# Ordering of the PSUM transpose buffer between the vector, scalar and tensor engines in the expert phase

A Trainium2 kernel in raw Bass, reviewed for correctness before it was run.

## The reference

~~~python
import jax, jax.numpy as jnp
from jax import lax
import numpy as np
D_MODEL = 1024
BATCH = 1
SEQ = 1024
DEPTH = 1
DEC_BATCH = 8
DEC_SEQ = 4
PAST_LEN = 8192
PAGE_SIZE = 128
D_MIX = D_MODEL
D_POOL = D_MIX // 2
POOL_WINDOWS = (2, 4, 8, 16)
POOL_GROUP = D_POOL // len(POOL_WINDOWS)
POOL_STATE = max(POOL_WINDOWS) - 1
D_CONV = D_MIX - D_POOL
CONV_WIDTH = 31
CONV_STATE = CONV_WIDTH - 1
D_IN = D_POOL + 2 * D_CONV
D_PLE = 256
N_KEYS = 128
N_EXPERTS = N_KEYS * N_KEYS
PEER_HEADS = 8
PEER_TOPK = 16
D_KEY = 256
D_HALF = D_KEY // 2
TOK_BLOCK = 128
EPS = 1e-6
kernel_name = 'hymba_pool_conformer_peer_decoder_step'
def rmsnorm(x, g):
    xf = x.astype(jnp.float32)
    y = xf * lax.rsqrt(jnp.mean(xf * xf, axis=-1, keepdims=True) + EPS)
    return (y * g.astype(jnp.float32)).astype(x.dtype)
def layernorm(x, g, b):
    xf = x.astype(jnp.float32)
    mu = jnp.mean(xf, axis=-1, keepdims=True)
    var = jnp.mean(jnp.square(xf - mu), axis=-1, keepdims=True)
    y = (xf - mu) * lax.rsqrt(var + EPS)
    return (y * g.astype(jnp.float32) + b.astype(jnp.float32)).astype(x.dtype)
def pool_mixer(a, prefix, pos0, w_pool, pool_scale):
    T = a.shape[1]
    full = jnp.concatenate([prefix, a], axis=1)
    c = jnp.cumsum(full.astype(jnp.float32), axis=1)
    c = jnp.pad(c, ((0, 0), (1, 0), (0, 0)))
    pos = pos0 + jnp.arange(T)
    P = POOL_STATE
    outs = []
    for g, w in enumerate(POOL_WINDOWS):
        sl = slice(g * POOL_GROUP, (g + 1) * POOL_GROUP)
        win_sum = c[:, P + 1:P + 1 + T, sl] - c[:, P + 1 - w:P + 1 - w + T, sl]
        cnt = jnp.minimum(pos + 1, w).astype(jnp.float32)[None, :, None]
        y = win_sum / cnt - a[:, :, sl].astype(jnp.float32)
        outs.append(jnp.einsum('btc,cd->btd', y.astype(a.dtype), w_pool[g]))
    y = jnp.concatenate(outs, axis=-1) * pool_scale
    return y, full[:, -POOL_STATE:]
def conv_module(z, prefix, w_dw, b_dw, ln_g, ln_b):
    val, gt = z[..., :D_CONV], z[..., D_CONV:]
    u = val * jax.nn.sigmoid(gt)
    full = jnp.concatenate([prefix, u], axis=1)
    y = lax.conv_general_dilated(full, w_dw[:, None, :], window_strides=(1,), padding='VALID',
                                 dimension_numbers=('NWC', 'WIO', 'NWC'),
                                 feature_group_count=D_CONV) + b_dw
    y = jax.nn.silu(layernorm(y, ln_g, ln_b))
    return y, full[:, -CONV_STATE:]
def peer(x, w_q, sub_keys, u_tab, v_tab):
    B, T, D = x.shape
    n = B * T
    xt = jnp.pad(x.reshape(n, D), ((0, (-n) % TOK_BLOCK), (0, 0)))
    xb = xt.reshape(-1, TOK_BLOCK, D)
    def block(xk):
        q = (xk @ w_q).reshape(TOK_BLOCK, PEER_HEADS, 2, D_HALF)
        s = jnp.einsum('thpc,hpkc->thpk', q, sub_keys).astype(jnp.float32)
        sv, si = lax.top_k(s, PEER_TOPK)
        cand = (sv[:, :, 0, :, None] + sv[:, :, 1, None, :]).reshape(TOK_BLOCK, PEER_HEADS, -1)
        cand_idx = (si[:, :, 0, :, None] * N_KEYS + si[:, :, 1, None, :]).reshape(TOK_BLOCK, PEER_HEADS, -1)
        top_s, top_j = lax.top_k(cand, PEER_TOPK)
        eidx = jnp.take_along_axis(cand_idx, top_j, axis=-1)
        gate = jax.nn.softmax(top_s, axis=-1)
        u = u_tab[eidx]
        v = v_tab[eidx]
        h = jax.nn.gelu(jnp.einsum('td,thkd->thk', xk, u).astype(jnp.float32))
        coef = (gate * h).astype(xk.dtype)
        return jnp.einsum('thk,thkd->td', coef, v)
    out = lax.map(block, xb).reshape(-1, D)[:n]
    return out.reshape(B, T, D)
def layer(h, p, pool_prefix, conv_prefix, pos0, g_mix, w_in, w_pool, pool_scale, w_dw, b_dw, ln_g, ln_b,
          w_out, g_ffn, w_q, sub_keys, u_tab, v_tab, g_ple, w_ple_gate, w_ple_proj):
    xn = rmsnorm(h, g_mix)
    z = jnp.einsum('btd,de->bte', xn, w_in)
    ya, new_pool = pool_mixer(z[..., :D_POOL], pool_prefix, pos0, w_pool, pool_scale)
    yb, new_conv = conv_module(z[..., D_POOL:], conv_prefix, w_dw, b_dw, ln_g, ln_b)
    h = h + jnp.einsum('btc,cd->btd', jnp.concatenate([ya, yb], axis=-1), w_out)
    h = h + peer(rmsnorm(h, g_ffn), w_q, sub_keys, u_tab, v_tab)
    gate = jax.nn.sigmoid(jnp.einsum('btd,de->bte', rmsnorm(h, g_ple), w_ple_gate))
    h = h + jnp.einsum('btp,pd->btd', p, w_ple_proj) * gate
    return h, new_pool, new_conv
def setup_inputs(seed: int = 0) -> dict:
    key = jax.random.key(seed)
    ks = jax.random.split(key, 32)
    nrm = lambda k, shape, s: jax.random.normal(k, shape, jnp.float32) * s
    gain = lambda k, shape: 1.0 + 0.05 * jax.random.normal(k, shape, jnp.float32)
    return {
        'x_prompt': nrm(ks[0], (BATCH, SEQ, D_MODEL), 1.0),
        'x_sample': nrm(ks[1], (DEC_BATCH, DEC_SEQ, D_MODEL), 1.0),
        'state_pool': nrm(ks[2], (DEPTH, DEC_BATCH, POOL_STATE, D_POOL), 1.0),
        'state_conv': nrm(ks[3], (DEPTH, DEC_BATCH, CONV_STATE, D_CONV), 0.5),
        'p_prompt': nrm(ks[4], (DEPTH, BATCH, SEQ, D_PLE), 1.0),
        'p_sample': nrm(ks[5], (DEPTH, DEC_BATCH, DEC_SEQ, D_PLE), 1.0),
        'g_mix': gain(ks[6], (DEPTH, D_MODEL)),
        'w_in': nrm(ks[7], (DEPTH, D_MODEL, D_IN), D_MODEL ** -0.5),
        'w_pool': nrm(ks[8], (DEPTH, len(POOL_WINDOWS), POOL_GROUP, POOL_GROUP), POOL_GROUP ** -0.5),
        'pool_scale': gain(ks[9], (DEPTH, D_POOL)),
        'w_dw': nrm(ks[10], (DEPTH, CONV_WIDTH, D_CONV), CONV_WIDTH ** -0.5),
        'b_dw': nrm(ks[11], (DEPTH, D_CONV), 0.02),
        'ln_g': gain(ks[12], (DEPTH, D_CONV)),
        'ln_b': nrm(ks[13], (DEPTH, D_CONV), 0.02),
        'w_out': nrm(ks[14], (DEPTH, D_MIX, D_MODEL), D_MIX ** -0.5),
        'g_ffn': gain(ks[15], (DEPTH, D_MODEL)),
        'w_q': nrm(ks[16], (DEPTH, D_MODEL, PEER_HEADS * D_KEY), D_MODEL ** -0.5),
        'sub_keys': nrm(ks[17], (DEPTH, PEER_HEADS, 2, N_KEYS, D_HALF), D_HALF ** -0.5),
        'u_tab': nrm(ks[18], (DEPTH, N_EXPERTS, D_MODEL), D_MODEL ** -0.5),
        'v_tab': nrm(ks[19], (DEPTH, N_EXPERTS, D_MODEL), 0.5),
        'g_ple': gain(ks[20], (DEPTH, D_MODEL)),
        'w_ple_gate': nrm(ks[21], (DEPTH, D_MODEL, D_MODEL), D_MODEL ** -0.5),
        'w_ple_proj': nrm(ks[22], (DEPTH, D_PLE, D_MODEL), D_PLE ** -0.5),
        'g_final': gain(ks[23], (D_MODEL,)),
    }
def reference(x_prompt, x_sample, state_pool, state_conv, p_prompt, p_sample, g_mix, w_in, w_pool, pool_scale,
              w_dw, b_dw, ln_g, ln_b, w_out, g_ffn, w_q, sub_keys, u_tab, v_tab, g_ple, w_ple_gate, w_ple_proj,
              g_final):
    hp, hs = x_prompt, x_sample
    B = x_prompt.shape[0]
    pool_p, conv_p, pool_s, conv_s = [], [], [], []
    for i in range(DEPTH):
        params = (g_mix[i], w_in[i], w_pool[i], pool_scale[i], w_dw[i], b_dw[i], ln_g[i], ln_b[i], w_out[i],
                  g_ffn[i], w_q[i], sub_keys[i], u_tab[i], v_tab[i], g_ple[i], w_ple_gate[i], w_ple_proj[i])
        zp_pool = jnp.zeros((B, POOL_STATE, D_POOL), x_prompt.dtype)
        zp_conv = jnp.zeros((B, CONV_STATE, D_CONV), x_prompt.dtype)
        hp, npool, nconv = layer(hp, p_prompt[i], zp_pool, zp_conv, 0, *params)
        pool_p.append(npool)
        conv_p.append(nconv)
        hs, spool, sconv = layer(hs, p_sample[i], state_pool[i], state_conv[i], PAST_LEN, *params)
        pool_s.append(spool)
        conv_s.append(sconv)
    y_prompt = rmsnorm(hp, g_final)
    y_sample = rmsnorm(hs, g_final)
    return (y_prompt, y_sample, jnp.stack(pool_p), jnp.stack(conv_p), jnp.stack(pool_s), jnp.stack(conv_s))
_drawn_inputs = setup_inputs
def setup_inputs(seed=0):
    import zlib
    import numpy as np
    out = dict(_drawn_inputs(seed))
    spreads = {}
    factors = {'ln_b': 3.036, 'g_ple': 7.688}
    for name, (base, spread) in spreads.items():
        noise = np.random.default_rng([zlib.crc32(name.encode()), seed]).standard_normal(out[name].shape)
        drawn = base * np.exp(spread * noise) if base else spread * noise
        out[name] = __import__('jax').numpy.asarray(drawn.astype(out[name].dtype))
    for name, factor in factors.items():
        out[name] = (out[name] * factor).astype(out[name].dtype)
    return out
~~~

## The kernel before

This version failed with a data race:

~~~text
PsumBankConflict: PSUM bank conflict (core 0): DVE READ(ex_turn) and the earlier Activation READ(ex_turn) both use PSUM bank 4, partitions 0-31, and nothing orders them: the earlier instruction is Activation instruction #160 and engine DVE is only synchronized with Activation instructions through #151. Two engines may not access one 2048-byte PSUM bank within the same 32-partition quadrant at the same time, reads included and whether or not their bytes overlap (here partitions 0-127 on Activation and 0-127 on DVE): the bank is one single-ported RAM per partition and the hardware does not arbitrate. On trn2 the NEFF runs to completion and NRT reports TRAINIUM_NC_ERROR_TYPE_PSUM_COLLISION (NRT_EXEC_COMPLETED_WITH_ERR, code 1004), a colliding read can return corrupted data and a colliding Activation or DVE write is mostly dropped; measured for every pairing of a PE write, an Activation read or write and a DVE read or write in one block, clean across quadrants and across banks. Order the two with a semaphore wait, or put them on different banks. (neuron-cc's scheduler fences such pairs, in a pass concourse does not run; Tile serializes the accesses to each PSUM bank.)
Prior Instruction I-10521 : ACT TensorCopy wait:S[ex_x_turned]>=1 out=[dt.float32@m_hT_set:[[8448, 128], [1056, 8], [1, 128]]] in=[dt.float32@ex_turn_set:[[1024, 128], [1, 1024]]]  update:S[ex_h_kept]++1
[cut]
~~~

Parts that the change does not touch are left out, as marked.

~~~python
from contextlib import ExitStack
import concourse.bass as bass
from concourse import mybir
ALU = mybir.AluOpType
ACT = mybir.ActivationFunctionType
AX_X = mybir.AxisListType.X
F32 = mybir.dt.float32
F32R = mybir.dt.float32r
U32 = mybir.dt.uint32
P = 128
D = 1024
DC = D // P
SEQ = 1024
DEC_B, DEC_S = 8, 4
TS = DEC_B * DEC_S
T = SEQ + TS
NTH = 3
TH = T // NTH
NT = SEQ // P + 1
LAST = SEQ - 2 * TH
D_HALF_MIX = 512
MC = D_HALF_MIX // P
WINDOWS = (2, 4, 8, 16)
POOL_PRE = max(WINDOWS) - 1
TAPS = 31
CONV_PRE = TAPS - 1
D_PLE = 256
HEADS = 8
TOPK = 16
NKEYS = 128
EPS = 1e-6
NEG = -3.0e38
VEC = {"g_mix": 0, "g_ffn": 8, "g_ple": 16, "g_final": 24, "pool_scale": 32, "b_dw": 36, "ln_g": 40, "ln_b": 44}
NVEC = 48
# ... lines 35 to 44 left out
ENDED = []
class Phase:
# ... lines 47 to 53 left out
    def sb(self, name, shape, dt=F32):
        return self.ctx.enter_context(self.nc.sbuf_tensor(f"{self.name}_{name}", shape, dt))
    def ps(self, name, shape):
        return self.ctx.enter_context(self.nc.psum_tensor(f"{self.name}_{name}", shape, F32))
    def sem(self, name):
        s = self.ctx.enter_context(self.nc.semaphore(f"{self.name}_{name}"))
# ... lines 60 to 254 left out
def normalise(nc, M, name, gain, hi, lo):
    with Phase(nc, name) as ph:
        NB = 4
# ... lines 258 to 663 left out
N_TILES = SEQ // P
U_RING = 8
V_RING = 7
DIAGS = 8
AHEAD = 2
KEPT = 4
PACK = P // TS
PROMPT_BLOCKS = N_TILES * HEADS
BLOCKS = PROMPT_BLOCKS + HEADS // PACK
HALVES = 2 * HEADS
FIRST = 3
UNITS = 3 * HALVES
EARLY = 8
WQ_RING = 3
HALF_D = D // 2
# ... lines 679 to 685 left out
def experts(nc, io, M):
    with Phase(nc, "ex") as ph:
# ... lines 688 to 736 left out
        g_in, meaned, rooted, inverted, folded = ph.sem("g_in"), ph.sem("meaned"), ph.sem("rooted"), ph.sem("inverted"), ph.sem("folded")
        x_turned, x_scaled, h_kept = ph.sem("x_turned"), ph.sem("x_scaled"), ph.sem("h_kept")
        added, squared, rooted3, inverted3 = ph.sem("added"), ph.sem("squared"), ph.sem("rooted3"), ph.sem("inverted3")
        x2_turned, x2_out, p_in, p_turned, p_out = ph.sem("x2_turned"), ph.sem("x2_out"), ph.sem("p_in"), ph.sem("p_turned"), ph.sem("p_out")
# ... lines 741 to 750 left out
        EARLIER, NEXT = {3: 0, 4: 2}, {3: 1, 4: 3, 5: 4, 6: 5, 7: 6}
# ... lines 752 to 806 left out
        def _(act):
# ... lines 808 to 829 left out
            def keep_tokens(t):
                act.wait_ge(x_turned, t + 1)
                out = M.hT[:, :, t * P:(t + 1) * P] if t < N_TILES else few_x[:, :, :]
                nc.scalar.copy(out, turn[:, :, :]).then_inc(h_kept, 1)
            def second_moment(t):
                n = rows(t)
# ... lines 836 to 961 left out
        def _(pe):
            def turn_free(tiles, epilogues):
                pe.wait_ge(x_scaled, tiles)
                pe.wait_ge(h_kept, tiles)
                if epilogues > 0:
                    pe.wait_ge(mixed, 2 * epilogues)
# ... lines 968 to 1048 left out
                if h == 0 and t > 0:
                    pe.wait_ge(added, t)
                final = HEADS - 1 if t < N_TILES else HEADS // PACK - 1
                for k in range(TOPK):
                    n = b * TOPK + k
                    if k == 0:
                        if s < UNITS:
                            query(s)
                        if h == 0 and t in EARLIER:
                            turn_free(t + 1, done)
                            turn_second(EARLIER[t])
                        if h == 3 and t in NEXT:
                            turn_free(t + 1, NEXT[t])
                            turn_second(NEXT[t])
                        if h == 1 and t == N_TILES:
                            turn_free(NT, N_TILES - 1)
                            turn_second(N_TILES - 1)
                        for half in range(2):
                            if h == 1 + half and t in EARLIER:
                                gate(EARLIER[t], half)
                            if h == 4 + half and t in NEXT:
                                gate(NEXT[t], half)
                        if h == 6 and t < N_TILES:
                            turn_free(t + 1, 0 if t < 3 else NEXT[t] + 1)
                            if t == N_TILES - 1:
                                pe.wait_ge(spread_out, 1)
                            turn_tokens(t + 1)
                    if k == 3:
                        if s < UNITS:
                            scores(s)
                    if k == 5:
                        if s < UNITS:
                            query(s + 1)
                        if h == 0 and t in EARLIER:
                            turn_embedding(EARLIER[t])
                        if h == 3 and t in NEXT:
                            turn_embedding(NEXT[t])
                        if h == 1 and t == N_TILES:
                            turn_embedding(N_TILES - 1)
                    if k == 8:
                        if s < UNITS:
                            scores(s + 1)
                        if h == 1 and t == N_TILES - 1:
                            turn_free(N_TILES, N_TILES - 2)
                            pe.wait_ge(few_ready, 1)
                            nc.tensor.matmul(flat(turn[:, 0:2, :]), repeat[:, :], few[:, :, :, :].rearrange("p a h k -> p (a h k)"),
                                             start=True, stop=True).then_inc(spread, 1)
                    if k == 12 and h == 1 and t == N_TILES:
                        gate(N_TILES - 1, 0)
                    pe.wait_ge(diaged, n + 1)
                    pe.wait_ge(v_in[n % V_RING], 16 * (n // V_RING + 1))
                    for half in range(2):
                        last = nc.tensor.matmul(acc[0:rows(t), half, :], diag[:, n % DIAGS, 0:rows(t)],
                                                v_row[n % V_RING][:, half * HALF_D:(half + 1) * HALF_D],
                                                start=(h == 0 and k == 0), stop=(h == final and k == TOPK - 1))
                    last.then_inc(v_summed, 1)
            gate(N_TILES - 1, 1)
            pe.wait_ge(mixed, 2 * N_TILES)
            turn_second(N_TILES)
            turn_embedding(N_TILES)
            gate(N_TILES, 0)
            gate(N_TILES, 1)
        @block.vector
        def _(dve):
            chain = Chain(dve, order)
            def pick(s):
                _, half, _, tiles = unit(s)
                dve.wait_ge(score_out, s + 1)
                scores_of = [(score[0:rows(t), s % 2, j, :], rest[0:rows(t), j, :], sv[0:rows(t), t, half, :], top_at[0:rows(t), j, :])
                             for j, t in enumerate(tiles)]
                for given, _, values, _ in scores_of:
                    last = nc.vector.max(values[:, 0:8], given)
                chain.step(last)
                for given, left, values, at in scores_of:
                    nc.vector.max_index(at[:, 0:8], values[:, 0:8], given)
                    last = nc.vector.match_replace(left, values[:, 0:8], given, NEG)
                chain.step(last)
                for _, left, values, _ in scores_of:
                    last = nc.vector.max(values[:, 8:16], left)
                chain.step(last)
                for _, left, values, at in scores_of:
                    last = nc.vector.max_index(at[:, 8:16], values[:, 8:16], left)
                chain.step(last)
                for j, t in enumerate(tiles):
                    last = nc.vector.tensor_copy(si[0:rows(t), t, half, :], top_at[0:rows(t), j, :])
                last.then_inc(picked, 1)
            def rank_head(t, h):
                n = rows(t)
                values, at = sv[0:n, t, 2 * h:2 * h + 2, :], si[0:n, t, 2 * h:2 * h + 2, :]
                chain.step(nc.vector.tensor_tensor(
                    cand[0:n], values[:, 0, :].unsqueeze(2).broadcast_to([n, TOPK, TOPK]),
                    values[:, 1, :].unsqueeze(1).broadcast_to([n, TOPK, TOPK]), ALU.add))
                chain.step(nc.vector.max(best[0:n, 0:8], flat(cand[0:n])))
                nc.vector.max_index(best_at[0:n, 0:8], best[0:n, 0:8], flat(cand[0:n]))
                chain.step(nc.vector.match_replace(cand_rest[0:n], best[0:n, 0:8], flat(cand[0:n]), NEG))
                chain.step(nc.vector.max(best[0:n, 8:16], cand_rest[0:n]))
                chain.step(nc.vector.max_index(best_at[0:n, 8:16], best[0:n, 8:16], cand_rest[0:n]))
                nc.vector.tensor_scalar(rank[0:n, 0, :], best_at[0:n, :], 4, None, ALU.logical_shift_right)
                chain.step(nc.vector.tensor_scalar(rank[0:n, 1, :], best_at[0:n, :], TOPK - 1, None, ALU.bitwise_and))
                for w in range(2):
                    last = nc.vector.tensor_tensor(same[0:n, w], M.iota[0:n, 0:TOPK].unsqueeze(1).broadcast_to([n, TOPK, TOPK]),
                                                   rank[0:n, w, :].unsqueeze(2).broadcast_to([n, TOPK, TOPK]), ALU.is_equal)
                chain.step(last)
                for w in range(2):
                    last = nc.vector.tensor_tensor(same[0:n, w], same[0:n, w], at[:, w, :].unsqueeze(1).broadcast_to([n, TOPK, TOPK]), ALU.mult)
                chain.step(last)
                for w in range(2):
                    last = nc.vector.tensor_reduce(idx[0:n, w, :], same[0:n, w], AX_X, ALU.add)
                chain.step(last)
            def rank_tile(r):
                rank_head(*divmod(r, HEADS))
                nc.vector.scalar_tensor_tensor(out=eidx[r % KEPT][:, :], in0=idx[:, 0, :], scalar=float(NKEYS),
                                               in1=idx[:, 1, :], op0=ALU.mult, op1=ALU.add).then_inc(ranked, 1)
                if r >= 2:
                    dve.wait_ge(exped, r - 1)
                nc.vector.tensor_tensor(shift[r % 2][:, :], best[:, :], best[:, 0:1].broadcast_to([P, TOPK]),
                                        ALU.subtract).then_inc(shifted, 1)
            def rank_sample(h):
                rank_head(N_TILES, h)
                nc.vector.scalar_tensor_tensor(out=few[:, 0, h, :], in0=idx[0:TS, 0, :], scalar=float(NKEYS),
                                               in1=idx[0:TS, 1, :], op0=ALU.mult, op1=ALU.add)
                last = nc.vector.tensor_tensor(few_expo[:, h, :], best[0:TS, :], best[0:TS, 0:1].broadcast_to([TS, TOPK]), ALU.subtract)
                if h == HEADS - 1:
                    last.then_inc(few_shifted, 1)
            def softmax_sample():
                dve.wait_ge(few_exped, 1)
                chain.step(nc.vector.tensor_reduce(few_norm[:, :], few_expo[:, :, :], AX_X, ALU.add))
                chain.step(nc.vector.reciprocal(few_norm[:, :], few_norm[:, :]))
                nc.vector.tensor_tensor(few[:, 1, :, :], few_expo[:, :, :], few_norm[:, :].unsqueeze(2).broadcast_to([TS, HEADS, TOPK]),
                                        ALU.mult).then_inc(few_ready, 1)
            def take_spread():
                dve.wait_ge(spread, 1)
                for s in range(PACK):
                    part, at = slice(s * TS, (s + 1) * TS), s * P // PACK
                    for e in range(2):
                        nc.vector.tensor_copy(few_gate[e][part, :], turn[part, 1, at + e * TOPK:at + (e + 1) * TOPK])
                        last = nc.vector.tensor_copy(few_idx[e][part, :], turn[part, 0, at + e * TOPK:at + (e + 1) * TOPK])
                last.then_inc(spread_out, 1)
            def coefficients(b):
                if b >= 2:
                    dve.wait_ge(diaged, TOPK * (b - 1))
                if b < PROMPT_BLOCKS:
                    dve.wait_ge(exped, b + 1)
                    chain.step(nc.vector.reciprocal(norm[b % KEPT][:, :], norm[b % KEPT][:, :]))
                    dve.wait_ge(gelued, b + 1)
                    nc.vector.scalar_tensor_tensor(out=coef[b % 2][:, :], in0=expo[b % KEPT][:, :], scalar=norm[b % KEPT][:, 0:1],
                                                   in1=hact[b % 2][:, :], op0=ALU.mult, op1=ALU.mult).then_inc(coefed, 1)
                else:
                    dve.wait_ge(gelued, b + 1)
                    nc.vector.tensor_tensor(coef[b % 2][:, :], few_gate[b - PROMPT_BLOCKS][:, :], hact[b % 2][:, :], ALU.mult).then_inc(coefed, 1)
            def dots(b, ks):
                for k in ks:
                    n = b * TOPK + k
                    dve.wait_ge(u_in[n % U_RING], 16 * (n // U_RING + 1))
                    if n >= 2:
                        dve.wait_ge(dotted, n - 1)
                    nc.vector.tensor_tensor_reduce(out=product[n % 2], in0=u_row[n % U_RING][:, :], in1=xn[:, :], scale=1.0, scalar=0.0,
                                                   op0=ALU.mult, op1=ALU.add, accum_out=hdot[b % 2][:, k:k + 1]).then_inc(dotted, 1)
            def add_sum(t):
                n = rows(t)
                dve.wait_ge(v_summed, TOPK * min(HEADS * (t + 1), BLOCKS))
                dve.wait_ge(h_kept, t + 1)
                nc.vector.tensor_tensor(kept(t), kept(t), acc[0:n, :, :].rearrange("p a (c e) -> p (a c) e", c=DC // 2), ALU.add).then_inc(added, 1)
            def invert3(e):
                n = rows(e)
                dve.wait_ge(rooted3, e + 1)
                nc.vector.reciprocal(rstd3[0:n, e:e + 1], std3[0:n, e:e + 1]).then_inc(inverted3, 1)
            def mix_half(e, half):
                n, part = rows(e), sig[0:rows(e), half * HALF_D:(half + 1) * HALF_D]
                dve.wait_ge(sigmoid, 2 * e + half + 1)
                nc.vector.tensor_tensor(part, part, halves[0:n, 1, :], ALU.mult).then_inc(mixed, 1)
            def add_mixed(e):
                dve.wait_ge(mixed, 2 * e + 2)
                nc.vector.tensor_tensor(kept(e), kept(e), sig[0:rows(e), :].rearrange("p (c e) -> p c e", c=DC), ALU.add).then_inc(x4_made, 1)
            def finish(e):
                n = rows(e)
                dve.wait_ge(rooted4, e + 1)
                nc.vector.reciprocal(rstd4[0:n, e:e + 1], std4[0:n, e:e + 1]).then_inc(inverted4, 1)
                dve.wait_ge(inverted4, e + 1)
                nc.vector.scalar_tensor_tensor(out=y[0:n, :].rearrange("p (c e) -> p c e", c=DC), in0=kept(e), scalar=rstd4[0:n, e:e + 1],
                                               in1=g_last[0:n, :].rearrange("p (c e) -> p c e", c=DC),
                                               op0=ALU.mult, op1=ALU.mult).then_inc(y_made, 1)
            nc.vector.tensor_copy(few_total[:, :].rearrange("p (s m) -> p s m", s=PACK),
                                  M.total[:, SEQ:T].unsqueeze(1).broadcast_to([P, PACK, TS])).then_inc(folded, 1)
            nc.vector.tensor_reduce(fold[:, :], M.ident[:, :].rearrange("p (s m) -> p m s", s=PACK), AX_X, ALU.add)
            nc.vector.tensor_copy(repeat[:, :].rearrange("p (s m) -> p s m", s=PACK),
                                  M.ident[0:TS, 0:TS].unsqueeze(1).broadcast_to([TS, PACK, TS]))
            nc.vector.tensor_copy(few_x[:, :, :].rearrange("p c (s m) -> p c s m", s=PACK),
                                  M.hT[:, :, SEQ:T].unsqueeze(2).broadcast_to([P, DC, PACK, TS])).then_inc(folded, 1)
            dve.wait_ge(rooted, 1)
            nc.vector.reciprocal(rstd[:, :], std[:, :]).then_inc(inverted, 1)
            for r in range(AHEAD):
                pick(2 * r)
                pick(2 * r + 1)
                dve.wait_ge(picked, 2 * r + 2)
                rank_tile(r)
            dve.wait_ge(g_in, 32)
            for b, (t, h) in enumerate(blocks):
                if h == 0:
                    dve.wait_ge(x_turned, t + 1)
                    if b:
                        dve.wait_ge(dotted, TOPK * b)
                    nc.vector.scalar_tensor_tensor(out=xn[:, :], in0=flat(turn[:, :, :]), scalar=rstd[:, t:t + 1], in1=g_ffn[:, :],
                                                   op0=ALU.mult, op1=ALU.mult).then_inc(x_scaled, 1)
                    dve.wait_ge(x_scaled, t + 1)
                if b >= 2:
                    dve.wait_ge(gelued, b - 1)
                dots(b, range(0, 2))
                if b:
                    coefficients(b - 1)
                dots(b, range(2, 4))
                s = 2 * AHEAD + 2 * b
                if s < UNITS:
                    pick(s)
                    dots(b, range(4, 6))
                    pick(s + 1)
                    dve.wait_ge(picked, s + 2)
                else:
                    if h == 1 and t in EARLIER:
                        invert3(EARLIER[t])
                    if h == 4 and t in NEXT:
                        invert3(NEXT[t])
                    if h == 3 and t in EARLIER:
                        mix_half(EARLIER[t], 0)
                    if h == 4 and t in EARLIER:
                        mix_half(EARLIER[t], 1)
                        add_mixed(EARLIER[t])
                    if h == 5 and t in EARLIER:
                        finish(EARLIER[t])
                    if h == 6 and t in NEXT:
                        mix_half(NEXT[t], 0)
                    if h == 7 and t in NEXT:
                        mix_half(NEXT[t], 1)
                        add_mixed(NEXT[t])
                    if h == 1 and t - 1 in NEXT:
                        finish(NEXT[t - 1])
                    dots(b, range(4, 6))
                if t > 0 and h == 1:
                    add_sum(t - 1)
                dots(b, range(6, 8))
                if b + AHEAD < PROMPT_BLOCKS:
                    rank_tile(b + AHEAD)
                dots(b, range(8, 10))
                if t == N_TILES - 2:
                    rank_sample(h)
                if t == N_TILES - 1 and h == 1:
                    softmax_sample()
                if t == N_TILES - 1 and h == 3:
                    take_spread()
                dots(b, range(10, TOPK))
            coefficients(BLOCKS - 1)
            invert3(N_TILES - 1)
            mix_half(N_TILES - 1, 0)
            add_sum(N_TILES)
            mix_half(N_TILES - 1, 1)
            add_mixed(N_TILES - 1)
            invert3(N_TILES)
            finish(N_TILES - 1)
            mix_half(N_TILES, 0)
            mix_half(N_TILES, 1)
            add_mixed(N_TILES)
            finish(N_TILES)
class Memory:
    pass
def decoder_step(nc, io):
    ENDED.clear()
    with Phase(nc, "m") as ph:
        M = Memory()
        M.ident, M.iota = ph.sb("ident", [P, P]), ph.sb("iota", [P, P])
        M.mean_d, M.mean_c = ph.sb("mean_d", [P, P]), ph.sb("mean_c", [P, P])
        M.vec = ph.sb("vec", [P, NVEC])
        M.eps = ph.sb("eps", [P, 1])
        M.hT, M.total = ph.sb("hT", [P, DC, T]), ph.sb("total", [P, T])
        M.pool_passed, M.dve_passed = ph.sem("pool_passed"), ph.sem("dve_passed")
        M.mix = ph.sb("mix", [P, DC, T])
        with Phase(nc, "m1") as p1:
            M.x_hi, M.x_lo = p1.sb("x_hi", [P, DC, T], F32R), p1.sb("x_lo", [P, DC, T], F32R)
            M.taps = p1.sb("taps", [P, MC, TAPS + 1])
            M.pool_pre = p1.sb("pool_pre", [P, MC, DEC_B * POOL_PRE])
            M.conv_pre = p1.sb("conv_pre", [P, MC, DEC_B * CONV_PRE])
            M.plast = p1.sb("plast", [P, MC, POOL_PRE * (1 + DEC_B)])
            M.ulast = p1.sb("ulast", [P, MC, CONV_PRE * (1 + DEC_B)])
            load_inputs(nc, io, M)
            normalise(nc, M, "n1", VEC["g_mix"], M.x_hi, M.x_lo)
            mixer(nc, io, M)
            with Phase(nc, "t2") as pt:
                ws = WeightStream(nc, pt, io["w_out"][0], DC)
                mixer_tail(nc, io, M, ws)
                out_projection(nc, M, ws)
        experts(nc, io, M)
_OUTS = [("y_prompt", (1, SEQ, D)), ("y_sample", (DEC_B, DEC_S, D)),
         ("pool_state_prompt", (1, 1, POOL_PRE, D_HALF_MIX)), ("conv_state_prompt", (1, 1, CONV_PRE, D_HALF_MIX)),
         ("pool_state_sample", (1, DEC_B, POOL_PRE, D_HALF_MIX)), ("conv_state_sample", (1, DEC_B, CONV_PRE, D_HALF_MIX))]
_INS = ["x_prompt", "x_sample", "state_pool", "state_conv", "p_prompt", "p_sample", "g_mix", "w_in", "w_pool", "pool_scale",
        "w_dw", "b_dw", "ln_g", "ln_b", "w_out", "g_ffn", "w_q", "sub_keys", "u_tab", "v_tab", "g_ple", "w_ple_gate",
        "w_ple_proj", "g_final"]
def kernel(**inputs):
    import numpy as _np
    import concourse.bacc as _bacc
    from concourse import mybir as _mybir
    from concourse.bass_utils import run_bass_kernel_spmd as _run
    nc = _bacc.Bacc("TRN2", target_bir_lowering=False, num_devices=1)
    arrays, io = {}, {}
    for name in _INS:
        a = _np.ascontiguousarray(inputs[name])
        arrays[f"in_{name}_dram"] = a
        io[name] = nc.dram_tensor(f"in_{name}_dram", a.shape, _mybir.dt.from_np(a.dtype), kind="ExternalInput").ap()
    for name, shape in _OUTS:
        io[name] = nc.dram_tensor(f"out_{name}_dram", shape, _mybir.dt.float32, kind="ExternalOutput").ap()
    decoder_step(nc, io)
    r = _run(nc, [arrays], core_ids=[0])
    return tuple(r.results[0][f"out_{name}_dram"] for name, _ in _OUTS)
~~~

## The change

The expert phase transposes each token tile into the PSUM buffer `turn`. The vector engine scales it from there into `xn`, and the scalar engine copies it into `M.hT` or `few_x` for the later residual add. The change makes the vector engine wait for the scalar engine's copy (`h_kept`) as well as for the transpose (`x_turned`). The two engines then no longer read the two `turn` banks at the same time.

~~~diff
--- before.py
+++ after.py
@@ -1245,8 +1245,9 @@
             dve.wait_ge(g_in, 32)
             for b, (t, h) in enumerate(blocks):
                 if h == 0:
                     dve.wait_ge(x_turned, t + 1)
+                    dve.wait_ge(h_kept, t + 1)
                     if b:
                         dve.wait_ge(dotted, TOPK * b)
                     nc.vector.scalar_tensor_tensor(out=xn[:, :], in0=flat(turn[:, :, :]), scalar=rstd[:, t:t + 1], in1=g_ffn[:, :],
                                                    op0=ALU.mult, op1=ALU.mult).then_inc(x_scaled, 1)
~~~

## The check

The check is the build for the chip, then a run in the instruction-level simulator with its race detector on. The run must end, and the outputs must be finite and agree with the reference within bounds. The ways it can end:

A. it passes
B. a data race: two accesses to the same memory (SBUF, PSUM or DRAM) that nothing orders, a PSUM bank conflict among them
C. a semaphore race: a wait that different increments can meet, or an increment or clear that is not ordered with a wait and can change what the wait sees
D. deadlock or hang: instructions wait on each other for ever, whether the build finds the cycle, the simulator stops, or the run times out
E. NaN or inf turns up in an output or on the way
F. wrong values: finite, but they differ from the reference by more than the check allows
G. a read of memory that was never written or still holds another tile's data, or an access out of bounds
H. the build refuses the kernel: no space, an operand or instruction that the hardware rules do not allow, or a check of the builder such as low-precision accumulation
I. the chip stops the program with an error

## The review, before the run

**The reported pair.** ACT reads `turn` in `keep_tokens(t)` and increments `h_kept`. DVE reads `turn` in the `xn` instruction. With `dve.wait_ge(h_kept, t + 1)`, the DVE read for tile t follows the (t+1)-th ACT copy. There are nine increments (t = 0..8), and the waits run from 1 to 9. Only ACT increments the semaphore, and PE and `add_sum` already wait on it, so no semaphore ambiguity is added. The reverse direction is closed by `pe.wait_ge(x_scaled, tiles)` and `pe.wait_ge(h_kept, tiles)` in `turn_free`. The Trainium skill's PSUM page counts read against read on one bank and quadrant as a collision, so a wait is the right kind of cure.

**Deadlock from the new wait.** For t = 0 the ACT copy had already run before the DVE read in the failing run, so it does not depend on that read. For later tiles, PE turns tile t+1 at `h == 6` of tile t. DVE needs it at block 8(t+1), before `coefficients(8t+7)`. If ACT's `keep_tokens(t+1)` sat behind work that needs `coefed` of block 8t+7, the two would wait for ever. Placed near h = 6, before that work, it is safe. The ACT loop is not shown, so this stays open at moderate risk.

**Other banks.**
- `acc`: DVE waits `v_summed`, and PE waits `added` at `h == 0`. Safe.
- `halves`: DVE reads index 1 after `sigmoid`. PE's guard between the two halves, inside `gate`, is hidden.
- `score`, which is in SBUF and not a bank: the first picks passed in the earlier run.

**SBUF reuse on DVE.**
- `xn`, which is in PSUM, is guarded by `dotted >= TOPK * b`.
- `hdot` is guarded by `gelued`, `coef` by `diaged`, and `product` by `dotted`.
- `y` has no visible wait for its store in `finish`. It would have to come through `rooted4`.

**Least trusted place: `turn` during tile 7.**
- PE writes the spread matmul into `turn[:, 0:2, :]` at (7,1), k = 8.
- DVE reads it in `take_spread()` in its block (7,3) = 59, after `dots(b, range(8, 10))`, and then increments `spread_out`.
- PE's only visible wait on `spread_out` is at `h == 6`, before `turn_tokens(t + 1)`.
- `NEXT[7] = 6`, so PE already runs `turn_free(8, 6)` and `turn_second(6)` at (7,3), k = 0. The visible part of `turn_free` waits only for `x_scaled >= 8`, `h_kept >= 8` and `mixed >= 12`. DVE meets all three before block 59.

Indirect order is also doubtful.
- At block 59, k = 0, PE has consumed the diagonals of block 58. Their coefficients come from DVE block 59 after only `dots(b, range(0, 2))`.
- The other route is the gather queue. If V gathers trail U gathers by one block of 16, V row 943 follows U row 959.
- With `U_RING = 8`, U row 959 needs `dotted >= 952`, which is k = 7 of block 59. `take_spread` comes after k = 9, so that route does not cover it.
- A V lag of at least 19 would cover it, as would a wait inside `turn_second` on something from DVE block (7,4), such as `inverted3`. Neither is visible.

Without such an edge, a PE write and a DVE read of the first `turn` bank are unordered. The earlier run stopped at block 0, so it never tested this point.

**Numerics, shapes and build.** The change adds one wait and touches no operand, dtype or allocation. The spread carries indices up to 16383 in an fp32 matmul against a 0/1 matrix, so they should stay exact. No new uninitialised read appears.

The reported conflict is cured, but the lifetime of the spread in `turn` is closed by no shown line.

A 0.38, B 0.42, C 0.02, D 0.09, E 0.01, F 0.05, G 0.01, H 0.01, I 0.01

Forecast: B

## The result

The version failed with a data race.

~~~text
PsumBankConflict: PSUM bank conflict (core 0): PE WRITE(ex_turn) and the earlier DVE READ(ex_turn) both use PSUM bank 4, partitions 0-31, and nothing orders them: the earlier instruction is DVE instruction #4420 and engine PE is only synchronized with DVE instructions through #4396. Two engines may not access one 2048-byte PSUM bank within the same 32-partition quadrant at the same time, reads included and whether or not their bytes overlap (here partitions 0-31 on DVE and 0-127 on PE): the bank is one single-ported RAM per partition and the hardware does not arbitrate. On trn2 the NEFF runs to completion and NRT reports TRAINIUM_NC_ERROR_TYPE_PSUM_COLLISION (NRT_EXEC_COMPLETED_WITH_ERR, code 1004), a colliding read can return corrupted data and a colliding Activation or DVE write is mostly dropped; measured for every pairing of a PE write, an Activation read or write and a DVE read or write in one block, clean across quadrants and across banks. Order the two with a semaphore wait, or put them on different banks. (neuron-cc's scheduler fences such pairs, in a pass concourse does not run; Tile serializes the accesses to each PSUM bank.)
Prior Instruction I-25327 : DVE TensorCopy out=[dt.uint32@ex_few_idx1_set:[[16, 32], [1, 16]]] in=[dt.float32@ex_turn_set+16:[[1024, 32], [1, 16]]] 
Current Instruction I-18399 :  PE Matmult wait:S[ex_added]>=7 out=[dt.float32@ex_turn_set:[[1024, 128], [1, 128]]] in=[dt.float32@m_ident_set:[[128, 128], [1, 128]], dt.float32@m_hT_set+768:[[8448, 128], [1, 128]]] start_tensor_calc=True stop_tensor_calc=True is_transpose=True tile_size=(128, 128) tile_position=(0, 0) 
~~~

## The repair

A later version passed the same check. Against the failing version:

~~~diff
--- before.py
+++ after.py
@@ -1053,31 +1053,31 @@
                     n = b * TOPK + k
                     if k == 0:
                         if s < UNITS:
                             query(s)
                         if h == 0 and t in EARLIER:
                             turn_free(t + 1, done)
                             turn_second(EARLIER[t])
                         if h == 3 and t in NEXT:
                             turn_free(t + 1, NEXT[t])
+                            if t == N_TILES - 1:
+                                pe.wait_ge(spread_out, 1)
                             turn_second(NEXT[t])
                         if h == 1 and t == N_TILES:
                             turn_free(NT, N_TILES - 1)
                             turn_second(N_TILES - 1)
                         for half in range(2):
                             if h == 1 + half and t in EARLIER:
                                 gate(EARLIER[t], half)
                             if h == 4 + half and t in NEXT:
                                 gate(NEXT[t], half)
                         if h == 6 and t < N_TILES:
                             turn_free(t + 1, 0 if t < 3 else NEXT[t] + 1)
-                            if t == N_TILES - 1:
-                                pe.wait_ge(spread_out, 1)
                             turn_tokens(t + 1)
                     if k == 3:
                         if s < UNITS:
                             scores(s)
                     if k == 5:
                         if s < UNITS:
                             query(s + 1)
                         if h == 0 and t in EARLIER:
                             turn_embedding(EARLIER[t])
~~~

## Which parts matter

Each of these was run through the same check:

- only the part of the repair at lines 1062 to 1062 (from `turn_second(NEXT[t])`) of the failing version: passed the check
- only the part of the repair at lines 1073 to 1074 (from `if t == N_TILES - 1:`) of the failing version: failed with a data race, as before

## Why

**The fault.** The DVE reads the spread gates and indices out of `turn` in `take_spread()`. The PE overwrites `turn` with the next transpose, and no wait orders the write after the read. The only printed wait on `spread_out` stands at `if h == 6 and t < N_TILES:`, three heads too late.

**Naming the pair.**
- The prior instruction writes `ex_few_idx1` on 32 partitions and reads `turn` at element 16. That is `take_spread()` with s = 0 and e = 1, reading `turn[part, 0, at + e * TOPK:...]` with `at` = 0.
- The current instruction transposes `m_hT` from element 768 = 6 × 128, which is token tile 6, and it waits for `ex_added` >= 7. Tile 6 is `NEXT[7]`, and neither entry of `EARLIER` is 6. So it is `turn_second(NEXT[t])` at t = 7, h = 3, k = 0.

**Order of events.**
- At (7,1), k = 8, the PE spreads `few` into `turn[:, 0:2, :]`.
- The DVE takes the spread in block 59, that is (7,3), after `dots(b, range(8, 10))`.
- At the start of its own (7,3), the PE calls `turn_free(8, 6)` and then `turn_second(6)`. The waits of `turn_free` that are printed need `x_scaled` >= 8, `h_kept` >= 8 and `mixed` >= 12. None of them comes after `take_spread()`: the eighth `x_scaled` belongs to block 56, `h_kept` 8 is ACT's copy of tile 7, and the twelfth `mixed` comes at (6,7).
- `added` >= 7 comes from `add_sum(6)` at (7,1).

**The gap in the message.** The PE is ordered after DVE instruction #4396, and the read is #4420. Suppose each printed DVE call takes one number and waits take none. Counting back from #4420, there are four copies, two dots (k = 8, 9), the sixteen calls of `rank_tile(61)` and two dots (k = 7, 6). #4396 then falls among the dots of block 59 that come before `rank_tile(61)`. The PE's order therefore reaches into block 59 but stops before `take_spread()`. Which hidden chain carries it that far is not settled.

**What the tested change did.** The added `dve.wait_ge(h_kept, t + 1)` orders the DVE read of `turn` after ACT's copy. The run now reaches DVE instruction #4420 without the earlier report. That report had stopped the earlier run at a DVE read that conflicts with ACT instruction #160, the copy of tile 0, before this second conflict could appear. The new wait has no bearing on the spread.

**The repair.** It adds `pe.wait_ge(spread_out, 1)` for `t == N_TILES - 1` before `turn_second(NEXT[t])`, and deletes the same wait at h == 6.
- The addition alone passes. `spread_out` rises once, on the last of sixteen copies in `take_spread()`, so the PE's first later write to `turn` follows all of those reads. This is a real ordering edge and does not merely silence the checker.
- The deletion alone fails as before. It is a clean-up: the PE runs in order, so once it has waited at (7,3) the same wait at (7,6) is already met.

**Why the earlier wait does not hang.** `take_spread()` needs `spread`, which the PE has raised at (7,1), before it waits at (7,3). No DVE wait printed between there and `take_spread()` asks for a PE result of (7,3) or later. The repaired version ran to its end.

The evidence does not settle why the fourth copy is named and not the first three, which read the same bank and quadrant.

## On a chip

Yes, harm is possible: the Trainium skill's PSUM page says that a PE write and a VectorE read of one bank and quadrant at the same time raise `PSUM_COLLISION`, with wrong data for the colliding read. By the code, a PE that runs ahead would also replace the spread with the transpose of tile 6 before `few_gate` and `few_idx` are copied. Whether chip timing brings the two together was not run.

## The review in hindsight

The review forecast B and named the pair before the run. The deciding step compared positions: `take_spread()` is called in DVE block 59 after the dots of k = 8 and 9, while `NEXT[7] = 6` makes the PE turn tile 6 at (7,3), k = 0, and the only printed wait on `spread_out` stands at h == 6. It then tested the indirect route with numbers: U row 959 needs `dotted` >= 952, which falls before `take_spread()`. The message agrees, since the PE was ordered into the DVE stream but 24 instructions short.

It also saw that the earlier run had stopped too soon to reach this place.

One loose phrase: in "DVE meets all three before block 59", `h_kept` is incremented by ACT in `keep_tokens`, as the review says elsewhere. The statement holds in substance, because the DVE itself waits for `h_kept` >= 8 in block 56, and that wait too says nothing about `take_spread()`.

## What to carry to other kernels

When one PSUM buffer serves several purposes in turn, list every writer in the producer's program order, and check that the wait for a reader stands before the first write after that read, not before a later one. Here the right semaphore was waited on, but three heads too late. A race report may name only the first conflict the run reaches, as the first report did here, so after curing it, follow the same buffer through the trips that run never reached.
